# One transformer trunk layer: two gated feed-forwards around a pooling-attention mixer

A Trainium2 kernel in Tile, and a series of changes to it. Each change is traced through the code, then its result is given.

Each `Set` streams a weight matrix through `raw` tiles, splits it into high and low halves, and multiplies it on the tensor engine into up to four PSUM banks of one group. `push` queues the products, `LAG = 2` steps behind the loads, and `turn_` runs one queued item followed by the functions planned for that step number. Side work is planned with `at`, `do`, `hop` and `with_bank`: `ada_plan` accumulates the modulation rows into `mcol` and `gates`, and `heads` runs attention over regions carved from the one tile `big`. Short products take a bank of the other group from `bank()`, and `hop` plans the read one step after the product; `ends` lists the steps after which the groups change over. Slots of the tags `raw`, `t2`, `acc` and the banks are given in written order, and waits between engines follow from recorded reads and writes.

## The inputs

The reference program's inputs, by name, type and shape:

~~~text
x: float32 [1, 256, 2048]
c: float32 [1, 2048]
w_ada: float32 [1, 2048, 18432]
b_ada: float32 [1, 18432]
g_ffn1: float32 [1, 2048]
w_ffn1_gu: float32 [1, 2048, 11264]
w_ffn1_down: float32 [1, 5632, 2048]
g_mix: float32 [1, 2048]
w_in: float32 [1, 2048, 6400]
pool_mix: float32 [1, 4, 256, 256]
pool_scale: float32 [1, 1024]
w_pool_up: float32 [1, 1024, 2048]
q_gain: float32 [1, 64]
k_gain: float32 [1, 64]
sinks: float32 [1, 16]
rel_bias: float32 [32, 16]
w_attn_up: float32 [1, 1024, 2048]
w_o: float32 [1, 2048, 2048]
g_ffn2: float32 [1, 2048]
w_ffn2_gu: float32 [1, 2048, 11264]
w_ffn2_down: float32 [1, 5632, 2048]
~~~

## The kernel

This version passes the check below. Parts that the changes do not touch are left out, as marked.

~~~python
from collections import deque
from contextlib import ExitStack
import concourse.bass as bass
import concourse.tile as tile
from concourse import mybir
from concourse._compat import with_exitstack
from concourse.masks import make_identity
F32 = mybir.dt.float32
F32R = mybir.dt.float32r
BF16 = mybir.dt.bfloat16
AF = mybir.ActivationFunctionType
ALU = mybir.AluOpType
AX = mybir.AxisListType
P = 128
D = 2048
S = 256
T = S // P
DFF = 5632
KD = D // P
KF = DFF // P
NH, NKV, HD = 16, 2, 64
POOL_WINDOWS = (2, 4, 8, 16)
PW = 1024
GW = 256
EPS = 1e-6
NEG = -1e30
CW = 512
SW = 1024
NB = 32
TOE = 384
RAW = 6
T2 = 3
TAIL = 4
TA, TB = 5, 4
NS = 7
LAG = 2
ROOM = 2.6
ROWS = 1.3
@with_exitstack
def trunk_layer(ctx, tc, x, c, w_ada, b_ada, g_ffn1, w_ffn1_gu, w_ffn1_down, g_mix, w_in,
                pool_mix, pool_scale, w_pool_up, q_gain, k_gain, sinks, rel_bias, w_attn_up,
                w_o, g_ffn2, w_ffn2_gu, w_ffn2_down, pool_w, onehot, out):
    nc = tc.nc
    pool = lambda name, bufs=1, **kw: ctx.enter_context(tc.tile_pool(name=name, bufs=bufs, **kw))
    const = pool("const")
    sb = pool("sb")
    ps = pool("ps", space=bass.MemoryType.PSUM)
    dram = pool("dram", space=bass.MemoryType.DRAM)
    uid = [0]
    def nm(s):
        uid[0] += 1
        return f"{s}_{uid[0]}"
    def t_(shape, tag, bufs=1, dt=F32):
        return sb.tile(list(shape), dt, tag=tag, bufs=bufs, name=nm(tag))
    cur, rr, held = [0], [0], set()
    def bank_at(i, shape):
        return ps.tile(list(shape), F32, tag=f"bank{i}", name=nm("bank"))
    def bank(shape=(P, CW)):
        for _ in range(4):
            rr[0] = (rr[0] + 1) % 4
            i = (1 - cur[0]) * 4 + rr[0]
            if i not in held:
                return bank_at(i, shape)
        raise RuntimeError("no bank free in the written order")
    ident = const.tile([P, P], F32, name="ident")
    make_identity(nc, ident)
    ones_f = const.tile([P, P], F32, name="ones_f")
    nc.gpsimd.memset(ones_f, 1.0)
    ones = const.tile([P, P], F32R, name="ones")
    nc.vector.tensor_copy(ones, ones_f)
    x_sb = const.tile([P, T, D], F32, name="x_sb")
    KG, KB = 3 * KD + PW // P, 6 * KD
    gcol = const.tile([P, KG], F32, name="gcol")
    bcol = const.tile([P, KB], F32, name="bcol")
    psc = gcol[:, 3 * KD:]
    cs = const.tile([P, KD], F32, name="cs")
    ctx.enter_context(tc.manual_schedule())
    late, plan, pushed, done = deque(), {}, [0], [0]
    def turn_():
        for f in late.popleft():
            f()
        for f in plan.pop(done[0], ()):
            f()
        done[0] += 1
    def push(f):
        late.append([f])
        pushed[0] += 1
        while len(late) > LAG:
            turn_()
    def drain():
        while late:
            turn_()
    def at(n, f, first=False):
        fs = plan.setdefault(max(n, done[0]), [])
        fs.insert(0, f) if first else fs.append(f)
    ends = set()
    def hop(n, f, g, early=False):
        while n in ends or early and n + 1 in ends:
            n += 1
        at(n, f)
        at(n + 1, g)
    def flush():
        drain()
        for n in sorted(plan):
            for f in plan.pop(n):
                f()
    busy, room = {}, {}
    def spread(n, m, cost, cap=9.0):
        out, left = [], 0.0
        while len(out) < m:
            r = room.get(n, ROOM)
            left = min(left, 2 * cost) + max(0.0, min(r - busy.get(n, 0.0), r * cap / ROOM))
            while left >= cost and len(out) < m:
                out.append(n)
                left -= cost
            n += 1
        return out
    def will(n, t):
        busy[n] = busy.get(n, 0.0) + t
    ada_v = w_ada[0].rearrange("(k p) n -> p k n", p=P)
    mcol = const.tile([P, 9, KD], F32, name="mcol")
    gates = {}
    def mod_col(j, b, c0):
        k, n = c0 // P, b.shape[1] // P
        d = t_([P, n, P], "t2", T2)
        nc.vector.tensor_tensor(d, b.rearrange("p (a q) -> p a q", a=n),
                                ident.unsqueeze(1).to_broadcast([P, n, P]), ALU.mult)
        m = mcol[:, j, k:k + n]
        nc.vector.tensor_reduce(m, d, AX.X, ALU.add)
        i, o = j // 3, j % 3
        bc = bcol[:, (2 * i + o) * KD + k:(2 * i + o) * KD + k + n]
        if o == 0:
            nc.vector.tensor_tensor(m, m, bc, ALU.add)
        else:
            nc.vector.scalar_tensor_tensor(out=m, in0=m, scalar=1.0, in1=bc, op0=ALU.add, op1=ALU.add)
            nc.vector.tensor_tensor(m, m, gcol[:, i * KD + k:i * KD + k + n], ALU.mult)
    def ada_plan(js, n0, cap=9.0):
        def sums(j, c0, a, n, o):
            got = []
            def halves():
                hi, lo = t_([P, CW], "t2", T2, F32R), t_([P, CW], "t2", T2, F32R)
                nc.scalar.copy(hi, a[0][:, o:o + CW])
                nc.vector.tensor_tensor(lo, a[0][:, o:o + CW], hi.bitcast(F32), ALU.subtract)
                got.extend((hi, lo))
            def prod():
                got.append(bank())
                nc.tensor.matmul(got[2], ones, got[0], start=True, stop=False)
                nc.tensor.matmul(got[2], ones, got[1], start=False, stop=True)
            def use():
                if j % 3 == 2:
                    if j not in gates:
                        gates[j] = t_([P, D], "gate", 1)
                    nc.scalar.activation(gates[j][:, c0 + o:c0 + o + CW], got[2], AF.Copy, scale=1.0 if j == 5 else 0.5)
                else:
                    mod_col(j, got[2], c0 + o)
            at(n, halves)
            hop(n + 2, prod, use, True)
            will(n, 0.65)
            if j % 3 != 2:
                will(n + 3, 1.7)
        for j, c0, a_w in js:
            a, r, nk = [], [], 2 * SW // a_w
            where = spread(n0, KD, 1.24 * a_w / SW, cap)
            for kk, n in enumerate(where):
                def go(j=j, c0=c0, kk=kk, a=a, r=r, w=a_w, nk=nk):
                    if kk == 0:
                        a.append(t_([P, w], "acc", 2))
                        if j % 3 == 2:
                            nc.gpsimd.memset(a[0], 0.0)
                            nc.gpsimd.dma_start(a[0][0:1, :], b_ada[0:1, j * D + c0:j * D + c0 + w])
                    if kk % nk == 0:
                        r[:] = [t_([P, nk, w], "raw", RAW)]
                        nc.sync.dma_start(r[0], ada_v[:, kk:kk + nk, j * D + c0:j * D + c0 + w])
                    sc = cs[:, kk:kk + 1]
                    if kk == 0 and j % 3 != 2:
                        nc.vector.tensor_scalar_mul(a[0], r[0][:, 0, :], sc)
                    else:
                        nc.vector.scalar_tensor_tensor(out=a[0], in0=r[0][:, kk % nk, :], scalar=sc, in1=a[0],
                                                       op0=ALU.mult, op1=ALU.add)
                at(n, go)
                will(n, 1.24 * a_w / SW)
            n0 = n
            for i in range(a_w // CW):
                sums(j, c0, a, n + 1 + 2 * i, i * CW)
    class Set:
        def __init__(self, w, nk, cols, stat, flip=True, late=False):
            self.w, self.nk, self.stat = w, nk, stat
            c0, cw = self.cols = cols
            self.chunks = [(o, min(CW, cw - o)) for o in range(0, cw, CW)]
            self.flip, self.late, self.banks = flip, late, None
            if not late:
                self.take()
        def take(self):
            if self.flip:
                cur[0] = 1 - cur[0]
            if self.late:
                held.update(range(cur[0] * 4, cur[0] * 4 + 4))
                self.group = cur[0]
            self.banks = [[bank_at(cur[0] * 4 + 2 * t + i, (P, w)) for i, (_, w) in enumerate(self.chunks)]
                          for t in range(T)]
        def load(self, k0, n):
            c0, cw = self.cols
            raw = t_([P, n, cw], "raw", RAW)
            nc.sync.dma_start(raw, self.w[k0 * P:(k0 + n) * P, c0:c0 + cw].rearrange("(k p) n -> p k n", p=P))
            return raw
        def hi_half(self, raw_k):
            wh = t_([P, self.cols[1]], "wh", 3, F32R)
            nc.scalar.copy(wh, raw_k)
            return wh
        def slot(self, where):
            cw = self.cols[1]
            if where == "w":
                return t_([P, cw], "wh", 3, F32R), t_([P, cw], "wl", 3, F32R)
            if isinstance(where, str):
                where = t_([P, 2, cw], where, RAW if where == "raw" else 1, F32R)
            return where[:, 0, :], where[:, 1, :]
        def prep(self, k, raw_k, extra=False, fine=False, given=None):
            c0, cw = self.cols
            if given is not None:
# ... lines 220 to 242 left out
        def free(self, t, i):
            held.discard(self.group * 4 + 2 * t + i)
            return self.banks[t][i]
        def pushes(self, ka, kb, k0=0, k1=None, between=None):
            grp = min(2 * SW // self.cols[1], 4)
            for a in range(ka, kb, grp):
                raw = self.load(a, min(grp, kb - a))
                for k in range(a, min(a + grp, kb)):
                    item = self.prep(k, raw[:, k - a, :])
                    if between is not None and k == ka:
                        between()
                    push(lambda item=item: [self.mm(item, t, None, k0, k1) for t in range(T)])
    ssq = const.tile([P, T, 5], F32, name="ssq")
    nc.gpsimd.memset(ssq, 2 * EPS)
    st = const.tile([P, 8, T], F32, name="st")
    def sumsq(t, n):
        junk = t_([P, CW], "junk", 1, BF16)
        nc.scalar.activation(junk, x_sb[:, t, n * CW:(n + 1) * CW], AF.Square, scale=(D / 2) ** -0.5,
                             accum_out=ssq[:, t, n:n + 1])
    def rsqrt2(v2, s0, r0, a):
        nc.scalar.activation(s0, v2, AF.Sqrt, scale=0.5)
        nc.vector.reciprocal(r0, s0)
        if v2.shape[1] == 1:
            nc.vector.scalar_tensor_tensor(out=a, in0=v2, scalar=r0, in1=r0, op0=ALU.mult, op1=ALU.mult)
        else:
            nc.vector.tensor_tensor(a, r0, r0, ALU.mult)
            nc.vector.tensor_tensor(a, a, v2, ALU.mult)
        nc.vector.tensor_scalar(a, a, -0.25, 1.5, ALU.mult, ALU.add)
    def rstd(t):
        v2, s0, r0, a = (st[:, i, t:t + 1] for i in range(4))
        nc.vector.tensor_reduce(v2, ssq[:, t, :], AX.X, ALU.add)
        rsqrt2(v2, s0, r0, a)
    def scaled(n, t):
        xn = t_([P, CW], "t2", T2)
        nc.vector.tensor_scalar(xn, x_sb[:, t, n * CW:(n + 1) * CW], st[:, 2, t:t + 1], st[:, 3, t:t + 1],
                                ALU.mult, ALU.mult)
        return xn
    def h_T(xn):
        b = bank()
        for f in range(4):
            nc.tensor.transpose(b[:, f * P:(f + 1) * P], xn[:, f * P:(f + 1) * P], ident)
        return b
    def h_mod(b, n, t, jb, hh, hl, direct=False, dve=(0, 2)):
        h = t_([P, 4, P], "t2", T2)
        e = (slice(None), slice(4 * n, 4 * n + 4), slice(t * P, (t + 1) * P))
# ... lines 288 to 304 left out
    def new_h():
        return t_([P, KD, S], "hh", 1, F32R), t_([P, KD, S], "hl", 1, F32R)
    def split_stat(src, kept=None):
        cache, placed = {}, {}
        def halves(hi, lo, k, n):
            nc.scalar.copy(hi, src[:, k:k + n, :])
            nc.vector.tensor_tensor(lo, src[:, k:k + n, :], hi.bitcast(F32), ALU.subtract)
            return hi, lo
# ... lines 313 to 328 left out
    def residual(banks, c0, jgate, after, toks=range(T), chunks=range(2)):
        for t in toks:
            for i in chunks:
                cs_ = slice(c0 + i * CW, c0 + (i + 1) * CW)
                y = t_([P, CW], "t2", T2)
                nc.vector.tensor_tensor(y, banks[t][i], gates[jgate][:, cs_], ALU.mult)
                nc.vector.tensor_tensor(x_sb[:, t, cs_], x_sb[:, t, cs_], y, ALU.add)
                after(t, (c0 + i * CW) // CW)
    def sqrt_table():
        nc.scalar.activation(st[:, 6, 0:1], ssq[:, 1, 1:2], AF.Sqrt)
# ... lines 339 to 353 left out
    def transition(s, c0, jgate, jb, nxt):
# ... lines 355 to 359 left out
        nx = [None] * TB
        def hi(k, where):
            nx[k] = (k, *n.slot(where), n.stat(k))
            nc.scalar.copy(nx[k][1], raw[k // 2][:, k % 2, :])
        def lo(k):
            nc.vector.tensor_tensor(nx[k][2], raw[k // 2][:, k % 2, :], nx[k][1].bitcast(F32), ALU.subtract)
# ... lines 366 to 421 left out
        rest = ((2, 0), (2, 1), (3, 0), (3, 1))
        for q, o in enumerate((0, 1, 3, 5)):
            at(n0 + o, lambda: bs.append(h_T(xs[-1])))
            if q < 3:
                at(n0 + o, lambda q=q: xs.append(scaled(*rest[q + 1])))
            at(n0 + o + 1, lambda q=q: [None for _ in h_mod(bs[q], *rest[q], jb, hh, hl, False, (0,))], True)
            will(n0 + o, 0.55)
            will(n0 + o + 1, 1.1)
        return n, hh, hl
    def turn_T(src, f0, n, actT, at_blocks, at_moves):
        z = []
        def blocks(t):
            if not z:
                z.append(t_([P, T, n], "raw", RAW))
            nc.vector.transpose(z[0][:, t, :], (src() if callable(src) else src)[:, t, 0:n])
        def move(i, j):
            k, m = f0 // P, n // P
            nc.scalar.copy(actT[32 * j:32 * j + 32, k:k + m, :].rearrange("p k (t i r) -> p k t i r", t=T, i=4)[:, :, :, i, :],
                           z[0][32 * i:32 * i + 32].rearrange("p t (k j r) -> p k t j r", j=4, r=32)[:, :, :, j, :])
        for t in range(T):
# ... lines 442 to 444 left out
    def ffn(w_gu, w_down, hh, hl, actT, f0, sg, g, jgate, after, js):
        stat = lambda k: (hh[:, k, :], hl[:, k, :])
        tk = [(t, i) for t in range(T) for i in range(2)]
        def silus(sg, banks):
            for t, i in tk:
                if i * CW < sg.shape[2]:
                    nc.scalar.activation(sg[:, t, i * CW:(i + 1) * CW], banks(t, i), AF.Silu)
        n, first = pushed[0], sg is not None
        if g is not None:
            n -= LAG
        for f in range(f0, DFF, SW):
            u = min(SW, DFF - f) / SW
            for i in range(KD * (1 if first else 2) - (TB if g is not None and f == f0 else 0)):
                room[n], busy[n] = ROOM * u, busy.get(n, 0.0) + 1.18 * u
                n += 1
            ends.update((n - 1, n - 1 - KD))
            first = False
            for i, v in enumerate((1.36, 1.36, 1.22, 1.22)):
                will(n - 1 + i * (2 if f + SW < DFF < f + 2 * SW and i > 1 else 1), v * u)
        ends.update((n + KF - 1, n + 2 * KF - TA - 1))
        for i in range(2 * KF):
            will(n + i, 1.18 + (0.34 if i < KF or not 4 <= i - KF < 4 + KD else 0.0))
        for i in range(4):
            will(n + KF - 1 + 2 * i, 1.36)
        ada_plan(js, pushed[0], ROWS)
        while f0 < DFF:
            fw = min(SW, DFF - f0)
            if sg is None:
                s, g = g or Set(w_gu, KD, (f0, fw), stat, late=True), None
                s.pushes(TB + LAG if s.banks else 0, KD)
                sg = t_([P, T, fw], "sg", 1)
                late[-1].append(lambda s=s, sg=sg: silus(sg, s.free))
            s = Set(w_gu, KD, (DFF + f0, fw), stat, late=True)
            s.pushes(0, KD)
            def times(t, i, s=s, sg=sg):
                a = sg[:, t, i * CW:(i + 1) * CW]
                nc.vector.tensor_tensor(a, s.free(t, i), a, ALU.mult)
            e = pushed[0] - 1
            for q, (t, i) in enumerate((t, i) for t in range(T) for i in range(len(s.chunks))):
                at(e + q // 2, lambda t=t, i=i, times=times: times(t, i), True)
            u = 2 if f0 + fw < DFF < f0 + fw + SW else 1
            turn_T(sg, f0, fw, actT, lambda t: e + u * (2 + t), lambda q: e + u * (5 + q))
            sg = None
            f0 += fw
        kept = (*new_h(), {})
        s = Set(w_down, KF, (0, SW), split_stat(actT, kept), late=True)
        s.pushes(0, KF)
        e = pushed[0] - 1
        for q, (t, i) in enumerate(tk):
            at(e + 2 * q, lambda t=t, i=i, s=s: (s.free(t, i), residual(s.banks, 0, jgate, lambda *a: None, (t,), (i,))), True)
            at(e + 2 * q + 1, lambda t=t, i=i: after(t, i))
        if jgate == 2:
            at(e + 9, sqrt_table)
        s = Set(w_down, KF, (SW, SW), split_stat(actT, kept), late=True)
        s.pushes(0, KF - TA, 0, KF)
        return s
    c_row = t_([KD, P], "t2", T2)
    nc.sync.dma_start(c_row, c[0].rearrange("(k p) -> k p", p=P))
    for t in range(T):
        nc.sync.dma_start(x_sb[:, t, :], x[0, t * P:(t + 1) * P, :])
    grow = t_([KG, P], "sh", 2)
    for i, g in enumerate((g_ffn1, g_mix, g_ffn2, pool_scale)):
        n = g.shape[1] // P
        nc.gpsimd.dma_start(grow[i * KD:i * KD + n, :], g[0].rearrange("(k p) -> k p", p=P))
# ... lines 509 to 512 left out
    rel = const.tile([NB + 1, NH], F32, name="rel")
    nc.gpsimd.memset(rel[NB:NB + 1, :], NEG)
    nc.gpsimd.dma_start(rel[0:NB, :], rel_bias)
    sink = const.tile([P, NH], F32, name="sink")
    nc.gpsimd.dma_start(sink, sinks[0:1, :].to_broadcast([P, NH]))
    gq = const.tile([P, 2], F32, name="gq")
# ... lines 519 to 521 left out
    flip = const.tile([P, P], F32, name="flip")
# ... lines 523 to 525 left out
    def ada_load(c0, w, k0):
        nk = SW // w
        raw = t_([P, nk, 2, w], "raw", RAW)
        for j in (1, 0):
            nc.sync.dma_start(raw[:, :, j, :], ada_v[:, k0:k0 + nk, j * D + c0:j * D + c0 + w])
        return raw
    def ada_acc(acc, r, kk, first):
        sc = cs[:, kk:kk + 1]
        if first:
            nc.vector.tensor_scalar_mul(acc, r, sc)
        else:
            nc.vector.scalar_tensor_tensor(out=acc, in0=r, scalar=sc, in1=acc, op0=ALU.mult, op1=ALU.add)
    def ada_col(k, n, j, sums):
        m = mcol[:, j, k:k + n]
        if j == 0:
            nc.vector.tensor_tensor(m, sums, bcol[:, k:k + n], ALU.add)
        else:
            nc.vector.scalar_tensor_tensor(out=m, in0=sums, scalar=1.0, in1=bcol[:, KD + k:KD + k + n],
                                           op0=ALU.add, op1=ALU.add)
            nc.vector.tensor_tensor(m, m, gcol[:, k:k + n], ALU.mult)
    def x_row(k, m=2):
        xn = t_([P, T, m * P], "t2", T2)
        for t in range(T):
            nc.scalar.activation(xn[:, t, :], x_sb[:, t, k * P:(k + m) * P], AF.Copy, scale=st[:, 4, t:t + 1])
        return xn
    def x_T(xn, b):
        for f in range(xn.shape[2] // P):
            for t in range(T):
                nc.tensor.transpose(b[:, f, t * P:(t + 1) * P], xn[:, t, f * P:(f + 1) * P], ident)
        return b
    def h_pair(b, k, m=2):
        h = t_([P, m, S], "t2", T2)
        for f in range(m):
            nc.scalar.activation(h[:, f, :], b[:, f, :], AF.Identity, scale=mcol[:, 1, k + f:k + f + 1],
                                 bias=mcol[:, 0, k + f:k + f + 1])
        nc.scalar.copy(hh[:, k:k + m, :], h)
        nc.vector.tensor_tensor(hl[:, k:k + m, :], h, hh[:, k:k + m, :].bitcast(F32), ALU.subtract)
# ... lines 563 to 575 left out
    def first_pe(kk, j):
        for a in range(2):
            nc.tensor.matmul(bsum[j][a], braw[kk // 4][:, kk % 4, j, a * P:(a + 1) * P], cs[:, kk:kk + 1],
                             start=kk == 0, stop=False)
    def first_dve(k0):
        for kk in range(k0 + 1, k0 + 4):
            ada_acc(acc0, braw[k0 // 4][:, kk - k0], kk, kk == 1)
# ... lines 583 to 649 left out
        def rows(kk, k=k, n=n, nk=nk, acc=acc, raw=raw):
            if kk == 0:
                acc.append(t_([P, 2, n * P], "acc", 2))
            if kk % nk == 0:
                raw[:] = [ada_load(k * P, n * P, kk)]
            ada_acc(acc[0], raw[0][:, kk % nk], kk, kk == 0)
        def end(k=k, n=n, acc=acc):
            b = bank((P, 2, n))
            for j in (1, 0):
                for a in range(n):
                    nc.tensor.matmul(b[:, j, a:a + 1], acc[0][:, j, a * P:(a + 1) * P], ones_f[:, 0:1],
                                     start=True, stop=True)
            for j in (1, 0):
                ada_col(k, n, j, b[:, j, :])
# ... lines 664 to 684 left out
    for i, k0, k1 in segs:
        s = Set(w_ffn1_gu[0], KD, cols[i], hstat, late=True)
        if n0 == 0:
            raw = t_([P, 2, SW], "raw", RAW)
            for k in range(2):
                nc.sync.dma_start(raw[:, k, :], w_ffn1_gu[0][k * P:(k + 1) * P, cols[i][0]:cols[i][0] + SW])
            h = t_([P, 2, S], "t2", T2)
            s0_ = s.hi_half(raw[:, 0, :])
            for f in range(2):
                nc.scalar.activation(hh[:, f, :], b0[:, f, :], AF.Identity, scale=mcol[:, 1, f:f + 1],
                                     bias=mcol[:, 0, f:f + 1])
                nc.vector.tensor_scalar(h[:, f, :], b0[:, f, :], mcol[:, 1, f:f + 1], mcol[:, 0, f:f + 1],
                                        ALU.mult, ALU.add)
# ... lines 698 to 700 left out
        else:
            s.pushes(k0, k1, k0, k1)
        n0 = pushed[0] - 1
        for q, (t, c_) in enumerate((t, c_) for t in range(T) for c_ in range(2)):
            at(n0 + (q // 2 if k1 > 2 else 0), lambda i=i, k0=k0, k1=k1, s=s, t=t, c_=c_: evac(i, k0, k1, s, t, c_), True)
        if k1 == KD and i in (4, 2, 0):
            turn_T(part[i + 1], i // 2 * SW, SW, actT, lambda t: n0 + 2 + t, lambda q: n0 + 5 + q // 2 * (2 if i else 1))
    toe = dram.tile([NH, TOE], F32, name="toe")
    oh = t_([NB + 1, TOE], "sh", 2)
    nc.gpsimd.dma_start(oh, onehot)
    tb = []
    def toe_prod():
        tb.append(bank((P, TOE)))
        nc.tensor.matmul(tb[0][:NH, :], rel, oh, start=True, stop=True)
    def toe_out():
        rt = t_([NH, TOE], "sl", 2)
        nc.vector.tensor_copy(rt, tb[0][:NH, :])
        nc.gpsimd.dma_start(toe, rt)
        nc.vector.tensor_scalar_mul(gq[:, 0:1], gq[:, 0:1], HD ** -0.5)
    hop(pushed[0] + 8, toe_prod, toe_out)
    s = ffn(w_ffn1_gu[0], w_ffn1_down[0], hh, hl, actT, NS // 2 * SW, part[NS - 1], None, 2, sumsq,
            [(j, c, SW) for j in (2, 4, 3) for c in (0, SW)] + [(7, 0, CW)])
    WI = w_in[0]
    QO, KO, UO, GA, GB = PW, PW + NH * HD, 0, PW + NH * HD + 2 * NKV * HD, PW + NH * HD + 2 * NKV * HD + D
    sQ, hh, hl = transition(s, SW, 2, 3, lambda stat: Set(WI, KD, (QO, PW), stat, flip=False, late=True))
    hstat2 = lambda k: (hh[:, k, :], hl[:, k, :])
    big = t_([P, KF * S], "big", 1)
    def carve(o, *shape):
        n = 1
        for s_ in shape:
            n *= s_
        assert o + n <= KF * S
        a = big[:, o:o + n]
        if len(shape) == 2:
            return a.rearrange("p (a b) -> p a b", b=shape[1])
        return a.rearrange("p (a b c) -> p a b c", b=shape[1], c=shape[2])
    q_sb = carve(0, T, PW)
    mixT = carve(0, 8, S)
    attnT = carve(2048, 8, S)
    u_sb = carve(4096, T, PW)
    kv_sb = carve(6144, T, 256)
    bias = carve(6144, 2, S)
    qT = carve(6656, 8, S)
    kT = carve(8704, NKV, S)
    vR = carve(9216, T, P)
    lg = carve(9472, 4, TOE)
    poolw = carve(9472, 4, TOE)
    sa_ = carve(4096, T, SW)
    mT = carve(6144, KD, S)
    n0 = pushed[0] - LAG
    nQ, nK = n0, n0 + KD - TB
    nU = nK + KD
    G = [nU + KD]
    Y, B, A = [], [], []
    for half_ in range(2):
        Y.append(G[-1] + KD)
        B.append(Y[-1] + 8)
        A.append(B[-1] + KD)
        G.append(A[-1] + 8)
    W0 = G.pop()
    W1 = W0 + KD
    first = [nK, nU, *G, *Y, *B, *A, W0, W1, W1 + KD - TA]
    ends.update(n - 1 for n in first)
    for n in range(nQ, W1 + KD - TA):
        u = 0.26 if nK <= n < nU else 1.0
        room[n] = ROOM * u
        will(n, 1.18 * u)
        if any(a <= n < a + 8 for a in Y + A) or n >= W0:
            will(n, 0.34)
    def do(n, cost, f):
        at(n, f)
        will(n, cost)
    NQK = NH + NKV
    qs = const.tile([P, 6, T, NQK], F32, name="qs")
    def qk_sums(t, o, src, h0, nh):
        w = nh * HD
        sq = t_([P, w], "t2", T2)
        nc.vector.tensor_tensor(sq, src[:, t, o:o + w], src[:, t, o:o + w], ALU.mult)
        nc.vector.tensor_reduce(qs[:, 0, t, h0:h0 + nh], sq.rearrange("p (h d) -> p h d", d=HD), AX.X, ALU.add)
    def qk_root():
        nc.vector.tensor_scalar(qs[:, 1], qs[:, 0], 2.0 / HD, 2 * EPS, ALU.mult, ALU.add)
        nc.scalar.activation(qs[:, 2], qs[:, 1], AF.Sqrt, scale=0.5)
    def qk_rsqrt():
        r0, a = qs[:, 3], qs[:, 4]
        nc.vector.reciprocal(r0, qs[:, 2])
        nc.vector.tensor_tensor(a, r0, r0, ALU.mult)
        nc.vector.tensor_tensor(a, a, qs[:, 1], ALU.mult)
        nc.vector.tensor_scalar(a, a, -0.25, 1.5, ALU.mult, ALU.add)
        nc.vector.tensor_tensor(qs[:, 5], r0, a, ALU.mult)
    def qk_scale(t):
        q3 = q_sb[:, t, :].rearrange("p (h d) -> p h d", d=HD)
        nc.vector.tensor_tensor(q3, q3, qs[:, 5, t, 0:NH].unsqueeze(2).to_broadcast([P, NH, HD]), ALU.mult)
        k3 = kv_sb[:, t, 0:P].rearrange("p (h d) -> p h d", d=HD)
        nc.vector.tensor_tensor(k3, k3, qs[:, 5, t, NH:NQK].unsqueeze(2).to_broadcast([P, NKV, HD]), ALU.mult)
    def with_bank(n, shape, f, g, early=False):
        b = []
        hop(n, lambda: (b.append(bank(shape)), f(b[0])), lambda: g(b[0]), early)
    def pair_T(n, src, f0, dst):
        def f(b):
            for a in range(2):
                for t in range(T):
                    nc.tensor.transpose(b[:, (2 * a + t) * P:(2 * a + t + 1) * P], src(t, f0 + a), ident)
        with_bank(n, (P, CW), f, lambda b: dst(f0, b))
    for t in range(T):
        do(nU + 1 + 2 * t, 1.4, lambda t=t: qk_sums(t, 0, q_sb, 0, 8))
        do(nU + 2 + 2 * t, 1.4, lambda t=t: qk_sums(t, CW, q_sb, 8, 8))
        do(nU + 5, 0.4, lambda t=t: qk_sums(t, 0, kv_sb, NH, NKV))
    do(nU + 5, 0.2, qk_root)
    do(nU + 6, 0.9, qk_rsqrt)
    for t in range(T):
        do(nU + 7 + t, 1.4, lambda t=t: qk_scale(t))
    def q_dst(f0, b):
        nc.scalar.activation(qT[:, f0:f0 + 2, :].rearrange("p a b -> p (a b)"), b, AF.Copy, scale=gq[:, 0:1])
    for a in range(0, 8, 2):
        pair_T(nU + 9 + a // 4, lambda t, f: q_sb[:, t, f * P:(f + 1) * P], a, q_dst)
    kds = t_([P, NKV, T, 2, HD], "sl", 2)
    def k_twice():
        for kv in range(NKV):
            for t in range(T):
                for r in range(2):
                    nc.vector.tensor_copy(kds[:, kv, t, r, :], kv_sb[:, t, kv * HD:(kv + 1) * HD])
    def k_turn(b):
        for kv in range(NKV):
            for t in range(T):
                o = kv * S + (T - 1 - t) * P
                nc.tensor.matmul(b[:, o:o + P], kds[:, kv, t].rearrange("p a b -> p (a b)"), flip, start=True, stop=True)
    def v_turn(b):
        for t in range(T):
            nc.tensor.matmul(b[:, t * P:(t + 1) * P], flip, kv_sb[:, t, P:2 * P], start=True, stop=True)
    do(nU + 9, 0.9, k_twice)
    with_bank(nU + 11, (P, CW), k_turn,
              lambda b: nc.scalar.activation(kT.rearrange("p a b -> p (a b)"), b, AF.Copy, scale=gq[:, 1:2]))
    with_bank(nU + 12, (P, S), v_turn, lambda b: nc.scalar.copy(vR.rearrange("p a b -> p (a b)"), b))
    pT_ = []
    def pool_prod(a):
        def f(b):
            if not pT_:
                pT_.append(t_([P, 8, S], "sg", 1))
            g = a // 2
            for f_ in range(2):
                lhs = lambda t: u_sb[:, t, (a + f_) * P:(a + f_ + 1) * P]
                nc.tensor.matmul(b[:, f_, :], lhs(0), poolw[:, g, 0:S], start=True, stop=False)
                nc.tensor.matmul(b[:, f_, P:S], lhs(1), poolw[:, g, S:TOE], start=False, stop=True)
        return f
    pm = []
    def pm_load():
        pm.append(t_([P, 8, GW], "raw", RAW))
        nc.sync.dma_start(pm[0], pool_mix[0].rearrange("g (k p) d -> p (g k) d", p=P))
    def mix_prod(a):
        def f(b):
            g, dd = a // 2, a % 2
            for k in range(2):
                nc.tensor.matmul(b, pm[0][:, 2 * g + k, dd * P:(dd + 1) * P], pT_[0][:, 2 * g + k, :],
                                 start=k == 0, stop=k == 1)
        return f
    at(nQ + 4, lambda: nc.sync.dma_start(poolw, pool_w.rearrange("g p n -> p g n")))
    at(G[0], pm_load)
    for a in range(0, 8, 2):
        with_bank(G[0] + 1 + a // 4, (P, 2, S), pool_prod(a),
                  lambda b, a=a: nc.vector.tensor_copy(pT_[0][:, a:a + 2, :], b))
        will(G[0] + 2 + a // 4, 0.7)
    for a in range(8):
        with_bank(G[0] + 4 + a // 2, (P, S), mix_prod(a),
                  lambda b, a=a: nc.scalar.activation(mixT[:, a, :], b, AF.Copy, scale=psc[:, a:a + 1]))
    am = const.tile([P, 2, 6, 2, 2], F32, name="am")
    spans = ((0, S), (S, TOE))
    pT = []
    def heads(n, g):
        h0, kv, l = 2 * g, g // 4, lg[:, 2 * (g % 2):2 * (g % 2) + 2, :]
        m, ng, sm, es, rc, dn = (am[:, g % 2, i] for i in range(6))
        snk = sink[:, h0:h0 + 2]
        def logits(i):
            def f(b):
                r = slice(i * HD, (i + 1) * HD)
                nc.tensor.matmul(b[:, 0:S], qT[r, g, P:2 * P], kT[r, kv, :], start=True, stop=True)
                nc.tensor.matmul(b[:, S:TOE], qT[r, g, 0:P], kT[r, kv, P:2 * P], start=True, stop=True)
            return f
        def add(i):
            def f(b):
                nc.vector.tensor_tensor(l[:, i, 0:S], b[:, 0:S], bias[:, i, :], ALU.add)
                nc.vector.tensor_tensor(l[:, i, S:TOE], b[:, S:TOE], bias[:, i, 0:P], ALU.add)
            return f
        def top():
            for blk, (a, e) in enumerate(spans):
                nc.vector.tensor_reduce(m[:, blk, :], l[:, :, a:e], AX.X, ALU.max)
                nc.vector.tensor_tensor(m[:, blk, :], m[:, blk, :], snk, ALU.max)
                nc.vector.tensor_tensor(es[:, blk, :], snk, m[:, blk, :], ALU.subtract)
            nc.vector.tensor_scalar_mul(ng, m, -1.0)
        def exps():
            nc.scalar.activation(es, es, AF.Exp)
            for i in range(2):
                for blk, (a, e) in enumerate(spans):
                    nc.scalar.activation(l[:, i, a:e], l[:, i, a:e], AF.Exp, bias=ng[:, blk, i:i + 1],
                                         accum_out=sm[:, blk, i:i + 1])
        def over():
            nc.vector.tensor_tensor(dn, sm, es, ALU.add)
            nc.vector.reciprocal(rc, dn)
        def parts():
            for i in range(2):
                for blk, (a, e) in enumerate(spans):
                    nc.scalar.mul(l[:, i, a:e], l[:, i, a:e], rc[:, blk, i:i + 1])
        def turn(i):
            def f(b):
                for c_ in range(3):
                    nc.tensor.transpose(b[:, c_ * P:(c_ + 1) * P], l[:, i, c_ * P:(c_ + 1) * P], ident)
            return f
        def turned(i):
            def f(b):
                if g % 2 == i == 0:
                    pT[:] = [t_([P, 3, 4, P], "sg", 1)]
                nc.scalar.copy(pT[0][:, :, 2 * (g % 2) + i, :], b.rearrange("p (g q) -> p g q", g=3))
            return f
        at(n - 1, lambda: nc.gpsimd.dma_start(bias, bass.AP(tensor=toe[:].tensor, offset=toe[:].offset + h0 * TOE,
                                                          ap=[[1, P], [TOE, 2], [1, S]])))
        for i in range(2):
            with_bank(n, (P, TOE), logits(i), add(i))
        will(n + 1, 1.4)
        do(n + 2, 1.5, top)
        at(n + 3, exps)
        do(n + 4, 0.3, over)
        at(n + 5, parts)
        for i in range(2):
            with_bank(n + 6, (P, TOE), turn(i), turned(i))
        if g % 2 == 0:
            return
        def out_prod(blk):
            def f(b):
                for hf in range(2):
                    r = slice(hf * HD, (hf + 1) * HD)
                    vs = slice(kv * HD, (kv + 1) * HD)
                    if blk:
                        nc.tensor.matmul(b[r], vR[:, 1, vs], pT[0][:, 0, hf::2, :], start=True, stop=False)
                        nc.tensor.matmul(b[r], vR[:, 0, vs], pT[0][:, 1, hf::2, :], start=False, stop=True)
                    else:
                        nc.tensor.matmul(b[r], vR[:, 0, vs], pT[0][:, 2, hf::2, :], start=True, stop=True)
            return f
        for blk in range(2):
            with_bank(n + 8, (P, 2, P), out_prod(blk),
                      lambda b, blk=blk: nc.vector.tensor_copy(attnT[:, g - 1:g + 1, blk * P:(blk + 1) * P], b), True)
        will(n + 9, 0.8)
    for half_ in range(2):
        for q in range(2):
            will(B[half_] - 1 + q, 1.4)
            if half_ == 0:
                will(A[0] + 11 + q, 1.22)
        for q in range(4):
            will(A[half_] + 7 + q, 1.4)
    for q in range(4):
        will(W1 - 1 + 2 * q, 1.4)
    for g, n in enumerate((3, 7, 10, 14, 17, 21, 25, 28)):
        heads(G[0] + n, g)
    ada_plan([(j, c, SW) for j in (5, 6) for c in (0, SW)] + [(7, CW, CW), (7, SW, SW)], nQ)
    tk = [(t, i) for t in range(T) for i in range(2)]
    def copies(s, dst, e):
        for t in range(T):
            for i, (o, w) in enumerate(s.chunks):
                at(e + t, lambda t=t, i=i, o=o, w=w: nc.scalar.copy(dst[:, t, o:o + w], s.free(t, i)), True)
    sQ.pushes(TB + LAG, KD)
    copies(sQ, q_sb, nK - 1)
    s = Set(WI, KD, (KO, 256), hstat2, late=True)
    s.pushes(0, KD)
    copies(s, kv_sb, nU - 1)
    s = Set(WI, KD, (UO, PW), hstat2, late=True)
    s.pushes(0, KD)
    copies(s, u_sb, G[0] - 1)
    def sig(s, e, dst):
        for q, (t, i) in enumerate(tk):
            at(e + q // 2, lambda t=t, i=i: nc.scalar.activation(dst()[:, t, i * CW:(i + 1) * CW], s.free(t, i), AF.Sigmoid), True)
    for half_ in range(2):
# ... lines 970 to 975 left out
        def pooled(t, i, s=s):
            a = sa_[:, t, i * CW:(i + 1) * CW]
            nc.vector.tensor_tensor(a, s.free(t, i), a, ALU.mult)
        for q, (t, i) in enumerate(tk):
            at(B[half_] - 1 + q // 2, lambda t=t, i=i, f=pooled: f(t, i), True)
        s = Set(WI, KD, (GB + c0, SW), hstat2, late=True)
        s.pushes(0, KD)
        sgb = []
        def sgb_(sgb=sgb):
            if not sgb:
                sgb.append(t_([P, T, SW], "sg", 1))
            return sgb[0]
        sig(s, A[half_] - 1, sgb_)
        s = Set(w_attn_up[0], 8, (c0, SW), split_stat(attnT), late=True)
        s.pushes(0, 8)
        def merged(t, i, s=s, sgb=sgb):
            o = slice(i * CW, (i + 1) * CW)
            a = sgb[0][:, t, o]
            nc.vector.tensor_tensor(a, s.free(t, i), a, ALU.mult)
            nc.vector.tensor_tensor(a, a, sa_[:, t, o], ALU.add)
# ... lines 996 to 1013 left out
    def store(t, n):
        nc.gpsimd.dma_start(ov[:, t, n * CW:(n + 1) * CW], x_sb[:, t, n * CW:(n + 1) * CW])
# ... lines 1016 to 1020 left out
    def end(t, a, e):
        o = slice(SW + a, SW + e)
        y = t_([P, e - a], "t2", T2)
        nc.vector.tensor_tensor(y, s.banks[t][a // CW][:, a % CW:a % CW + e - a], gates[8][:, o], ALU.mult)
        nc.vector.tensor_tensor(x_sb[:, t, o], x_sb[:, t, o], y, ALU.add)
        nc.sync.dma_start(ov[:, t, o], x_sb[:, t, o])
# ... lines 1027 to 1031 left out
_INS = ['x', 'c', 'w_ada', 'b_ada', 'g_ffn1', 'w_ffn1_gu', 'w_ffn1_down', 'g_mix', 'w_in', 'pool_mix',
        'pool_scale', 'w_pool_up', 'q_gain', 'k_gain', 'sinks', 'rel_bias', 'w_attn_up', 'w_o',
        'g_ffn2', 'w_ffn2_gu', 'w_ffn2_down']
_OUTS = [((1, S, D), 'float32')]
# ... lines 1036 to 1055 left out
def kernel(**inputs):
# ... lines 1057 to 1063 left out
    for name in _INS:
        a = _np.ascontiguousarray(inputs[name])
        arrays[f"in_{name}_dram"] = a
        args.append(nc.dram_tensor(f"in_{name}_dram", a.shape, _mybir.dt.from_np(a.dtype), kind="ExternalInput").ap())
    for name, a in zip(("pool_w", "onehot"), _shape_constants()):
        arrays[f"const_{name}_dram"] = a
        args.append(nc.dram_tensor(f"const_{name}_dram", a.shape, _mybir.dt.from_np(a.dtype), kind="ExternalInput").ap())
    for i, (shape, dtype) in enumerate(_OUTS):
        dt = _mybir.dt.from_np(_np.dtype(dtype))
        args.append(nc.dram_tensor(f"out_{i}_dram", shape, dt, kind="ExternalOutput").ap())
# ... lines 1074 to 1078 left out
~~~

## The check

Each version is built for the chip and then run in the instruction-level simulator with its race detector on. The run must end, and the outputs must be finite and agree with the reference within bounds. A version can fail by a data race (a PSUM bank conflict among them), a semaphore race, a deadlock, NaN or inf, wrong values, a read of memory that it has not written, or a refusal by the build. The simulator fills memory that was never written with NaN and refuses most reads of bytes that still belong to an earlier tile. Tile gives a tile its slot at its first write; tiles of one tag take their slots in the order in which the code first writes them, while other ready work may be reordered; a deadlock over slots is found when the kernel is built.

## Change 1, to the kernel above

~~~diff
--- before.py
+++ after.py
@@ -160,7 +160,7 @@
                 will(n + 3, 1.7)
         for j, c0, a_w in js:
             a, r, nk = [], [], 2 * SW // a_w
-            where = spread(n0, KD, 1.24 * a_w / SW, cap)
+            where = spread(n0, KD, 1.24 * a_w / SW)
             for kk, n in enumerate(where):
                 def go(j=j, c0=c0, kk=kk, a=a, r=r, w=a_w, nk=nk):
                     if kk == 0:
@@ -466,7 +466,7 @@
             will(n + i, 1.18 + (0.34 if i < KF or not 4 <= i - KF < 4 + KD else 0.0))
         for i in range(4):
             will(n + KF - 1 + 2 * i, 1.36)
-        ada_plan(js, pushed[0], ROWS)
+        ada_plan(js, pushed[0])
         while f0 < DFF:
             fw = min(SW, DFF - f0)
             if sg is None:
@@ -719,7 +719,7 @@
         nc.vector.tensor_scalar_mul(gq[:, 0:1], gq[:, 0:1], HD ** -0.5)
     hop(pushed[0] + 8, toe_prod, toe_out)
     s = ffn(w_ffn1_gu[0], w_ffn1_down[0], hh, hl, actT, NS // 2 * SW, part[NS - 1], None, 2, sumsq,
-            [(j, c, SW) for j in (2, 4, 3) for c in (0, SW)] + [(7, 0, CW)])
+            [(j, c, SW) for j in (2, 4, 3) for c in (0, SW)] + [(7, 0, CW), (7, CW, CW)])
     WI = w_in[0]
     QO, KO, UO, GA, GB = PW, PW + NH * HD, 0, PW + NH * HD + 2 * NKV * HD, PW + NH * HD + 2 * NKV * HD + D
     sQ, hh, hl = transition(s, SW, 2, 3, lambda stat: Set(WI, KD, (QO, PW), stat, flip=False, late=True))
@@ -895,10 +895,9 @@
         def over():
             nc.vector.tensor_tensor(dn, sm, es, ALU.add)
             nc.vector.reciprocal(rc, dn)
-        def parts():
             for i in range(2):
                 for blk, (a, e) in enumerate(spans):
-                    nc.scalar.mul(l[:, i, a:e], l[:, i, a:e], rc[:, blk, i:i + 1])
+                    nc.vector.tensor_scalar_mul(l[:, i, a:e], l[:, i, a:e], rc[:, blk, i:i + 1])
         def turn(i):
             def f(b):
                 for c_ in range(3):
@@ -910,17 +909,16 @@
                     pT[:] = [t_([P, 3, 4, P], "sg", 1)]
                 nc.scalar.copy(pT[0][:, :, 2 * (g % 2) + i, :], b.rearrange("p (g q) -> p g q", g=3))
             return f
-        at(n - 1, lambda: nc.gpsimd.dma_start(bias, bass.AP(tensor=toe[:].tensor, offset=toe[:].offset + h0 * TOE,
+        at(n - 1, lambda: nc.sync.dma_start(bias, bass.AP(tensor=toe[:].tensor, offset=toe[:].offset + h0 * TOE,
                                                           ap=[[1, P], [TOE, 2], [1, S]])))
         for i in range(2):
             with_bank(n, (P, TOE), logits(i), add(i))
         will(n + 1, 1.4)
         do(n + 2, 1.5, top)
         at(n + 3, exps)
-        do(n + 4, 0.3, over)
-        at(n + 5, parts)
+        do(n + 4, 1.2, over)
         for i in range(2):
-            with_bank(n + 6, (P, TOE), turn(i), turned(i))
+            with_bank(n + 5, (P, TOE), turn(i), turned(i))
         if g % 2 == 0:
             return
         def out_prod(blk):
@@ -935,9 +933,9 @@
                         nc.tensor.matmul(b[r], vR[:, 0, vs], pT[0][:, 2, hf::2, :], start=True, stop=True)
             return f
         for blk in range(2):
-            with_bank(n + 8, (P, 2, P), out_prod(blk),
+            with_bank(n + 7, (P, 2, P), out_prod(blk),
                       lambda b, blk=blk: nc.vector.tensor_copy(attnT[:, g - 1:g + 1, blk * P:(blk + 1) * P], b), True)
-        will(n + 9, 0.8)
+        will(n + 8, 0.8)
     for half_ in range(2):
         for q in range(2):
             will(B[half_] - 1 + q, 1.4)
@@ -949,7 +947,7 @@
         will(W1 - 1 + 2 * q, 1.4)
     for g, n in enumerate((3, 7, 10, 14, 17, 21, 25, 28)):
         heads(G[0] + n, g)
-    ada_plan([(j, c, SW) for j in (5, 6) for c in (0, SW)] + [(7, CW, CW), (7, SW, SW)], nQ)
+    ada_plan([(j, c, SW) for j in (5, 6) for c in (0, SW)] + [(7, SW, SW)], nQ)
     tk = [(t, i) for t in range(T) for i in range(2)]
     def copies(s, dst, e):
         for t in range(T):
~~~

The change drops the row cap, moves the `(7, CW, CW)` job into the first `ffn`, folds `parts` into `over`, starts `turn` and `out_prod` one step earlier, and loads `bias` through `nc.sync`. Two things are to be checked: whether each `raw` slot's last read is written before the tile that reuses it, and whether each `bias` load follows the `toe` store and the previous pair's `add`.

`go` makes a `raw` tile only at `kk % nk == 0`, the steps that `spread` returns never fall, and the next job starts at `n0 = n`. All two rows of a 1024-wide tile, or four of a 512-wide one, are therefore written before the next tile is made, wherever the rows land. A plan thus has one `raw` tile open at a time, as before the change, and every other maker of `raw` tiles keeps its place, so the six slots suffice as they did.

`toe_out` is planned nine steps after the push count before the first `ffn`; the first load stands at `G[0] + 2`, behind that `ffn`. The load waits on the recorded store of `toe`. The Trainium skill's DMA page says a shared queue orders no such pair, so `nc.sync` gives nothing up. Loads stand at `G[0]` plus 2, 6, 9, 13, 16, 20, 24, 27 and `add` at 4, 8, 11, 15, 18, 22, 26, 29: each load follows the previous `add`.

`over` at `n + 4` still precedes `turn`, and each `out_prod` follows the `turned` of its pair and stands before the `turned` that makes the next `pT`. Row 7 stays whole: columns 0–3, 4–7 and 8–15 each have a job.

Verdict: it passes the check.

Result: the version passed the check.

## Change 2, to the kernel above

~~~diff
--- before.py
+++ after.py
@@ -828,9 +828,9 @@
         for t in range(T):
             nc.tensor.matmul(b[:, t * P:(t + 1) * P], flip, kv_sb[:, t, P:2 * P], start=True, stop=True)
     do(nU + 9, 0.9, k_twice)
-    with_bank(nU + 11, (P, CW), k_turn,
+    with_bank(nU + 12, (P, CW), k_turn,
               lambda b: nc.scalar.activation(kT.rearrange("p a b -> p (a b)"), b, AF.Copy, scale=gq[:, 1:2]))
-    with_bank(nU + 12, (P, S), v_turn, lambda b: nc.scalar.copy(vR.rearrange("p a b -> p (a b)"), b))
+    with_bank(nU + 13, (P, S), v_turn, lambda b: nc.scalar.copy(vR.rearrange("p a b -> p (a b)"), b))
     pT_ = []
     def pool_prod(a):
         def f(b):
~~~

The change plans `k_turn` and `v_turn`, with the copies that fill `kT` and `vR`, one step later each. Two things are to be checked: whether `v_turn` has read `kv_sb` before the first `bias` load writes the same bytes of `big`, and whether both banks are read before the next `Set` takes their group.

`kv_sb` is `carve(6144, T, 256)` and `bias` is `carve(6144, 2, S)`: both are elements 6144 to 6655 of `big`. `k_twice` reads `kv_sb` at `nU + 9`, and `v_turn` now reads it at `nU + 13`. `G[0]` is `nU + KD`, or `nU + 16`, and the first pair starts at `G[0] + 3`, so its `bias` load is planned at `G[0] + 2`, or `nU + 18`. That is five steps after the last read of `kv_sb`, and the load waits on it as a recorded write after a read. `kT` is filled at `nU + 13` and first read by `logits` at `nU + 19`.

`ends` holds `G[0] - 1`, which is `nU + 15`, so `hop` leaves 12 and 13 where they are. `k_turn` is read at `nU + 13` and `v_turn` at `nU + 14`, both before the changeover that follows `nU + 15`. At `nU + 13` the copy to `kT` was planned before `v_turn`, so the first bank is read before the second product asks for one.

Verdict: it passes the check.

Result: the version passed the check.

## Change 3, on top of change 1

~~~diff
--- before.py
+++ after.py
@@ -35,7 +35,6 @@
 NS = 7
 LAG = 2
 ROOM = 2.6
-ROWS = 1.3
 @with_exitstack
 def trunk_layer(ctx, tc, x, c, w_ada, b_ada, g_ffn1, w_ffn1_gu, w_ffn1_down, g_mix, w_in,
                 pool_mix, pool_scale, w_pool_up, q_gain, k_gain, sinks, rel_bias, w_attn_up,
@@ -94,8 +93,8 @@
         fs = plan.setdefault(max(n, done[0]), [])
         fs.insert(0, f) if first else fs.append(f)
     ends = set()
-    def hop(n, f, g, early=False):
-        while n in ends or early and n + 1 in ends:
+    def hop(n, f, g):
+        while n in ends or n + 1 in ends:
             n += 1
         at(n, f)
         at(n + 1, g)
@@ -105,11 +104,10 @@
             for f in plan.pop(n):
                 f()
     busy, room = {}, {}
-    def spread(n, m, cost, cap=9.0):
+    def spread(n, m, cost):
         out, left = [], 0.0
         while len(out) < m:
-            r = room.get(n, ROOM)
-            left = min(left, 2 * cost) + max(0.0, min(r - busy.get(n, 0.0), r * cap / ROOM))
+            left = min(left, 2 * cost) + max(0.0, room.get(n, ROOM) - busy.get(n, 0.0))
             while left >= cost and len(out) < m:
                 out.append(n)
                 left -= cost
@@ -134,7 +132,7 @@
         else:
             nc.vector.scalar_tensor_tensor(out=m, in0=m, scalar=1.0, in1=bc, op0=ALU.add, op1=ALU.add)
             nc.vector.tensor_tensor(m, m, gcol[:, i * KD + k:i * KD + k + n], ALU.mult)
-    def ada_plan(js, n0, cap=9.0):
+    def ada_plan(js, n0):
         def sums(j, c0, a, n, o):
             got = []
             def halves():
@@ -154,13 +152,10 @@
                 else:
                     mod_col(j, got[2], c0 + o)
             at(n, halves)
-            hop(n + 2, prod, use, True)
-            will(n, 0.65)
-            if j % 3 != 2:
-                will(n + 3, 1.7)
+            hop(n + 2, prod, use)
         for j, c0, a_w in js:
             a, r, nk = [], [], 2 * SW // a_w
-            where = spread(n0, KD, 1.24 * a_w / SW)
+            where = spread(n0, KD, 1.28 * a_w / SW)
             for kk, n in enumerate(where):
                 def go(j=j, c0=c0, kk=kk, a=a, r=r, w=a_w, nk=nk):
                     if kk == 0:
@@ -178,7 +173,7 @@
                         nc.vector.scalar_tensor_tensor(out=a[0], in0=r[0][:, kk % nk, :], scalar=sc, in1=a[0],
                                                        op0=ALU.mult, op1=ALU.add)
                 at(n, go)
-                will(n, 1.24 * a_w / SW)
+                will(n, 1.28 * a_w / SW)
             n0 = n
             for i in range(a_w // CW):
                 sums(j, c0, a, n + 1 + 2 * i, i * CW)
@@ -455,7 +450,7 @@
         for f in range(f0, DFF, SW):
             u = min(SW, DFF - f) / SW
             for i in range(KD * (1 if first else 2) - (TB if g is not None and f == f0 else 0)):
-                room[n], busy[n] = ROOM * u, busy.get(n, 0.0) + 1.18 * u
+                room[n], busy[n] = ROOM * u, busy.get(n, 0.0) + 1.22 * u
                 n += 1
             ends.update((n - 1, n - 1 - KD))
             first = False
@@ -463,7 +458,7 @@
                 will(n - 1 + i * (2 if f + SW < DFF < f + 2 * SW and i > 1 else 1), v * u)
         ends.update((n + KF - 1, n + 2 * KF - TA - 1))
         for i in range(2 * KF):
-            will(n + i, 1.18 + (0.34 if i < KF or not 4 <= i - KF < 4 + KD else 0.0))
+            will(n + i, 1.22 + (0.34 if i < KF or not 4 <= i - KF < 4 + KD else 0.0))
         for i in range(4):
             will(n + KF - 1 + 2 * i, 1.36)
         ada_plan(js, pushed[0])
@@ -764,7 +759,7 @@
     for n in range(nQ, W1 + KD - TA):
         u = 0.26 if nK <= n < nU else 1.0
         room[n] = ROOM * u
-        will(n, 1.18 * u)
+        will(n, 1.22 * u)
         if any(a <= n < a + 8 for a in Y + A) or n >= W0:
             will(n, 0.34)
     def do(n, cost, f):
@@ -792,9 +787,9 @@
         nc.vector.tensor_tensor(q3, q3, qs[:, 5, t, 0:NH].unsqueeze(2).to_broadcast([P, NH, HD]), ALU.mult)
         k3 = kv_sb[:, t, 0:P].rearrange("p (h d) -> p h d", d=HD)
         nc.vector.tensor_tensor(k3, k3, qs[:, 5, t, NH:NQK].unsqueeze(2).to_broadcast([P, NKV, HD]), ALU.mult)
-    def with_bank(n, shape, f, g, early=False):
+    def with_bank(n, shape, f, g):
         b = []
-        hop(n, lambda: (b.append(bank(shape)), f(b[0])), lambda: g(b[0]), early)
+        hop(n, lambda: (b.append(bank(shape)), f(b[0])), lambda: g(b[0]))
     def pair_T(n, src, f0, dst):
         def f(b):
             for a in range(2):
@@ -934,7 +929,7 @@
             return f
         for blk in range(2):
             with_bank(n + 7, (P, 2, P), out_prod(blk),
-                      lambda b, blk=blk: nc.vector.tensor_copy(attnT[:, g - 1:g + 1, blk * P:(blk + 1) * P], b), True)
+                      lambda b, blk=blk: nc.vector.tensor_copy(attnT[:, g - 1:g + 1, blk * P:(blk + 1) * P], b))
         will(n + 8, 0.8)
     for half_ in range(2):
         for q in range(2):
~~~

The change makes every `hop` avoid steps whose successor is in `ends`, simplifies `spread`, raises some row costs and drops the bookings for `sums`. Two things are to be checked: whether each pair's `add` is written before its `top` and before the next `bias` load, and whether every tile from `bank()` is read before its bank is retaken.

`ends` contains `Y[0] - 1`, which is `G[0] + 15`. The pair `g = 3` starts at `n = G[0] + 14`. The new test `n in ends or n + 1 in ends` rejects 14 and then 15, so its `logits` move to `G[0] + 16` and `add` to `G[0] + 17`. The rest of the pair does not move: `top` stays at `n + 2`, which is `G[0] + 16`, and `exps` at `G[0] + 17`.

So `top` runs before `add`. It reads `lg[:, 2:4]` as pair 1 left it: weights that `over` scaled by `rc`, none above 1. At `G[0] + 17` `add` writes the new logits, then `exps` subtracts that old maximum from them. The gains in the logits are inputs, so nothing in the code bounds the exponent, and a logit more than about 88 above `m` becomes inf in fp32, first in `l[:, 0, 0:S]`.

Pair 4 also loads `bias` at `G[0] + 16`, before pair 3's `add`, so that sum takes the wrong heads' bias. This only gives wrong finite values, seen at the final comparison. The banks hold: no product planned by `hop` is parted from its read by a changeover. At `G[0] + 16` six products of `heads` ask for four banks, so the two `logits` wait for the reads of `out_prod` at `G[0] + 17`, which do not depend on them.

Verdict: it produces NaN or inf.

Result: the version produced NaN or inf.

~~~text
NonfiniteError: dt.float32@big_1131_6186_set+10240:[[11264, 128], [1, 256]]_acted has 1104 nonfinite elements, 3.369140625%
~~~

## Change 4, on top of change 2

~~~diff
--- before.py
+++ after.py
@@ -30,7 +30,6 @@
 TOE = 384
 RAW = 6
 T2 = 3
-TAIL = 4
 TA, TB = 5, 4
 NS = 7
 LAG = 2
@@ -812,7 +811,7 @@
     def q_dst(f0, b):
         nc.scalar.activation(qT[:, f0:f0 + 2, :].rearrange("p a b -> p (a b)"), b, AF.Copy, scale=gq[:, 0:1])
     for a in range(0, 8, 2):
-        pair_T(nU + 9 + a // 4, lambda t, f: q_sb[:, t, f * P:(f + 1) * P], a, q_dst)
+        pair_T(nU + 10 + a // 4, lambda t, f: q_sb[:, t, f * P:(f + 1) * P], a, q_dst)
     kds = t_([P, NKV, T, 2, HD], "sl", 2)
     def k_twice():
         for kv in range(NKV):
@@ -896,9 +895,9 @@
             nc.vector.tensor_tensor(dn, sm, es, ALU.add)
             nc.vector.reciprocal(rc, dn)
         def parts():
-            for i in range(2):
-                for blk, (a, e) in enumerate(spans):
-                    nc.scalar.mul(l[:, i, a:e], l[:, i, a:e], rc[:, blk, i:i + 1])
+            for blk, (a, e) in enumerate(spans):
+                nc.scalar.mul(l[:, 0, a:e], l[:, 0, a:e], rc[:, blk, 0:1])
+                nc.vector.tensor_scalar_mul(l[:, 1, a:e], l[:, 1, a:e], rc[:, blk, 1:2])
         def turn(i):
             def f(b):
                 for c_ in range(3):
@@ -917,10 +916,9 @@
         will(n + 1, 1.4)
         do(n + 2, 1.5, top)
         at(n + 3, exps)
-        do(n + 4, 0.3, over)
-        at(n + 5, parts)
+        do(n + 4, 1.2, over)
         for i in range(2):
-            with_bank(n + 6, (P, TOE), turn(i), turned(i))
+            with_bank(n + 5, (P, TOE), turn(i), turned(i))
         if g % 2 == 0:
             return
         def out_prod(blk):
@@ -935,9 +933,9 @@
                         nc.tensor.matmul(b[r], vR[:, 0, vs], pT[0][:, 2, hf::2, :], start=True, stop=True)
             return f
         for blk in range(2):
-            with_bank(n + 8, (P, 2, P), out_prod(blk),
-                      lambda b, blk=blk: nc.vector.tensor_copy(attnT[:, g - 1:g + 1, blk * P:(blk + 1) * P], b), True)
-        will(n + 9, 0.8)
+            with_bank(n + 7, (P, 2, P), out_prod(blk),
+                      lambda b, blk=blk: nc.vector.tensor_copy(attnT[:, g - 1:g + 1, blk * P:(blk + 1) * P], b))
+        will(n + 8, 0.8)
     for half_ in range(2):
         for q in range(2):
             will(B[half_] - 1 + q, 1.4)
@@ -949,7 +947,7 @@
         will(W1 - 1 + 2 * q, 1.4)
     for g, n in enumerate((3, 7, 10, 14, 17, 21, 25, 28)):
         heads(G[0] + n, g)
-    ada_plan([(j, c, SW) for j in (5, 6) for c in (0, SW)] + [(7, CW, CW), (7, SW, SW)], nQ)
+    ada_plan([(j, c, SW) for j in (5, 6) for c in (0, SW)] + [(7, SW, SW)], nQ)
     tk = [(t, i) for t in range(T) for i in range(2)]
     def copies(s, dst, e):
         for t in range(T):
~~~

The change moves the `q_sb` transposes later and `turn` and `out_prod` earlier, rewrites `parts`, and edits the `heads` plan entries and the `ada_plan` list at `nQ`. Two things are to be checked: whether every span of `l` is multiplied by `rc` before `turn` reads it, and whether some planned job writes each column of `mcol` row 7 before `h_mod` reads it.

`over` still writes only `dn` and `rc`, and the product with `rc` lives in `parts`. The plan is now `do(n + 4, 1.2, over)` followed by `turn` at `n + 5`; the line `at(n + 5, parts)` is gone and nothing replaces it. `turn` therefore transposes unnormalised exponentials, and `attnT` is wrong. Those values are finite and show only in the comparison after the run.

`mod_col` writes `mcol[:, j, k:k + n]` with `k = c0 // P` and `n = 512 // 128 = 4`. For row 7 the first `ffn` carries `(7, 0, CW)`, which fills columns 0 to 3. `(7, SW, SW)` at `nQ` makes two sums, at 1024 and 1536, and fills 8 to 15. `(7, CW, CW)` has left the list, so columns 4 to 7 have no writer. `mcol` comes from `const.tile` without a memset, and `ada_col` fills rows 0 and 1 only.

Row 7 is the scale for `g_ffn2`. `h_mod` takes four columns per chunk, and chunk 1 needs `4:8`. The simulator refuses that read during the run, before any comparison; a chip would scale 512 features by leftover bytes.

Verdict: it reads memory that it has not written, or goes out of bounds.

Result: the version read memory that it had not written, or went out of bounds.

~~~text
RuntimeError: Attempt to read data for sbuf tensor mcol_81 (id: 13) accessed memory that's uninitialized
~~~
